# A change to a kernel

A Trainium2 kernel in Tile. Each change is traced through the code before it is run; then its result is given, and at the end why.

## The inputs

From the reference program:

~~~python
D_MODEL = 1024
BATCH = 1
SEQ = 1024
DEPTH = 1
DEC_BATCH = 1
DEC_SEQ = 32
PAST_LEN = 512
CHUNK = 64
N_META = 16
Q_BLOCK = 128
N_GROUPS = 4
GROUP_W = D_MODEL // N_GROUPS
HEAD_DIM = 64
N_HEADS = GROUP_W // HEAD_DIM
LRU_BLOCKS = 4
LRU_BW = GROUP_W // LRU_BLOCKS
LRU_C = 8.0
CONV_W = 4
D_FF = 2816
FFN_CONV = 3
ALPHA = (2.0 * DEPTH) ** 0.25
BETA_INIT = (8.0 * DEPTH) ** -0.25
LN_EPS = 1e-5
RMS_EPS = 1e-6
IN_SPLITS = (GROUP_W, GROUP_W,
             GROUP_W, GROUP_W, GROUP_W, N_HEADS,
             GROUP_W, GROUP_W, GROUP_W,
             GROUP_W, GROUP_W, GROUP_W, N_HEADS, N_HEADS, GROUP_W)
D_IN = 12 * GROUP_W + 3 * N_HEADS
STATE_NAMES = ('lru_conv', 'lru_h', 'fox_k', 'fox_v', 'fox_logf', 'sb_k', 'sb_v', 'dn_conv', 'dn_S', 'ffn_conv')
kernel_name = 'hybrid_streaming_encoder_step'
_first_inputs = setup_inputs
_narrow_inputs = setup_inputs
~~~

The reference program's inputs, by name, type and shape:

~~~text
x_prompt: float32 [1, 1024, 1024]
x_sample: float32 [1, 32, 1024]
state_lru_conv: float32 [1, 1, 3, 256]
state_lru_h: float32 [1, 1, 256]
cache_fox_k: float32 [1, 1, 512, 4, 64]
cache_fox_v: float32 [1, 1, 512, 4, 64]
cache_fox_logf: float32 [1, 1, 512, 4]
cache_sb_k: float32 [1, 1, 512, 4, 64]
cache_sb_v: float32 [1, 1, 512, 4, 64]
state_dn_conv: float32 [1, 1, 3, 768]
state_dn_S: float32 [1, 1, 4, 64, 64]
state_ffn_conv: float32 [1, 1, 2, 2816]
meta_tokens: float32 [16, 1024]
ln_in_g: float32 [1024]
ln_in_b: float32 [1024]
w_in: float32 [1, 1024, 3084]
b_in: float32 [1, 3084]
lru_conv_w: float32 [1, 4, 256]
lru_conv_b: float32 [1, 256]
lru_w_a: float32 [1, 4, 64, 64]
lru_b_a: float32 [1, 256]
lru_w_x: float32 [1, 4, 64, 64]
lru_b_x: float32 [1, 256]
lru_lambda: float32 [1, 256]
dn_conv_w: float32 [1, 4, 768]
dn_a_log: float32 [1, 4]
dn_dt_bias: float32 [1, 4]
dn_norm_g: float32 [1, 64]
grp_norm_g: float32 [1, 3, 256]
w_o: float32 [1, 1024, 1024]
ln1_g: float32 [1, 1024]
ln1_b: float32 [1, 1024]
ffn_w_in: float32 [1, 1024, 5632]
ffn_conv_w: float32 [1, 3, 2816]
ffn_conv_b: float32 [1, 2816]
ffn_w_out: float32 [1, 2816, 1024]
ln2_g: float32 [1, 1024]
ln2_b: float32 [1, 1024]
~~~

## The kernel

This version passes the check below. Parts that the changes do not touch are left out, as marked.

~~~python
import math
from contextlib import ExitStack, contextmanager
import concourse.bass as bass
import concourse.tile as tile
from concourse import mybir
F32 = mybir.dt.float32
F32R = mybir.dt.float32r
I32 = mybir.dt.int32
AF = mybir.ActivationFunctionType
OP = mybir.AluOpType
AX = mybir.AxisListType
P = 128
D = 1024
NS = 32
NM = 16
SEQ = 1024
T = NS + NM + SEQ
PAST = 512
NH = 4
HD = 64
DFF = 2816
NFT = DFF // P
ALPHA = 2.0 ** 0.25
LN_EPS = 1e-5
RMS_EPS = 1e-6
NEG = -1e30
UW = 1080
TB = [(0, 48)] + [(48 + 128 * i, 128) for i in range(8)]
CH = [(0, 304), (304, 384), (688, 384)]
CHTB = [(0, 1, 2), (3, 4, 5), (6, 7, 8)]
C_LRU_X, C_LRU_G = 0, 256
C_FQ, C_FK, C_FV, C_FF = 512, 768, 1024, 1280
C_SQ, C_SK, C_SV = 1284, 1540, 1796
C_DQ, C_DK, C_DV, C_DAB, C_DG = 2052, 2308, 2564, 2820, 2828
def AP(t, offset, ap):
    return bass.AP(tensor=t.tensor, offset=t.offset + offset, ap=ap)
class Gen:
    def __init__(self, tc, ins, outs, ctx):
        self.tc, self.nc, self.I, self.O, self.ctx = tc, tc.nc, ins, outs, ctx
        self.n = 0
        self.tab_users = []
        self.mmi, self.wide = 0, True
        tp = lambda name, bufs, **k: ctx.enter_context(tc.tile_pool(name=name, bufs=bufs, **k))
        self.cp = tp("cp", 1)
        self.up = tp("up", NU)
        self.wp = tp("wp", 2)
        self.tp = tp("tp", 2)
        self.hp = tp("hp", 1)
        self.pp = tp("pp", 2, space=bass.MemoryType.PSUM)
        self.banks, self.pq = None, None
        self.psum(6, 0)
        self.dp = tp("dp", 1, space=bass.MemoryType.DRAM)
    def nm(self, s):
        self.n += 1
        return f"{s}_{self.n}"
    def C(self, shape, name, dt=F32):
        return self.cp.tile(shape, dt, name=name, tag=name)
    def U(self, name="u", dt=F32, w=UW):
        t = self.up.tile([P, UW], dt, name=self.nm(name), tag="U")
        return t if w == UW else t[:, :w]
    def S(self, shape, tag, bufs=2, dt=F32):
        return self.tp.tile(shape, dt, name=self.nm(tag), tag=tag, bufs=bufs)
    def H(self, name, w=384, dt=F32):
        return self.hp.tile([P, 384], dt, name=self.nm(name), tag="h1", bufs=NH1)[:, :w]
    def S1(self, name, n=256):
        return self.tp.tile([P, 256], F32, name=self.nm(name), tag="s1", bufs=NS1)[:, :n]
    def psum(self, single, pairs):
        if self.banks:
            self.banks.close()
        self.banks = ExitStack()
        self.pq = self.banks.enter_context(self.tc.tile_pool(name=self.nm("pq"), bufs=2, space=bass.MemoryType.PSUM))
        self.nps, self.npw = single, pairs
    def PS(self, name="ps"):
        return self.pq.tile([P, 512], F32, name=self.nm(name), tag="ps", bufs=self.nps)
    def PW(self, name="pw"):
        return self.pq.tile([P, 2, 512], F32, name=self.nm(name), tag="pw", bufs=self.npw)
    def MM(self, name="mm"):
        self.mmi = (self.mmi + 1) % 8
        if self.wide and self.mmi >= 2:
            return self.PS()
        return self.pp.tile([P, 512], F32, name=self.nm(name), tag="mm", bufs=2)
    def act(self, out, in_, f, bias=0.0, scale=1.0, **k):
        if f == AF.Copy:
            return self.nc.scalar.activation(out, in_, f, scale=scale, **k)
        r = self.nc.scalar.activation(out, in_, f, bias=bias, scale=scale, **k)
        if f in TABLES["all"]:
            assert f in TABLES[self.tab], (f, self.tab)
            self.order(r.ins, self.tab_load)
            self.tab_users.append(r.ins)
        return r
    @contextmanager
    def first(self):
        p = self.tc.cur_priority
        self.tc.cur_priority = p - 100000
        yield
        self.tc.cur_priority = p + (self.tc.cur_priority - (p - 100000))
    def order(self, later, earlier):
        self.tc.add_manual_dep(later, earlier.name,
                               mybir.DependencyInfo(mybir.DependencyClass.NoSync, mybir.DependencyReason.DATA),
                               reason="activation table")
    def table(self, name):
        ld = self.nc.scalar.preload_act_table_set(name).ins
        for u in self.tab_users:
            self.order(ld, u)
        self.tab, self.tab_load, self.tab_users = name, ld, []
    def tt(self, out, a, b, op, eng=None):
        return (eng or self.nc.vector).tensor_tensor(out, a, b, op)
    def ts(self, out, a, s1, s2, op0, op1=None, eng=None):
        eng = eng or self.nc.vector
        if op1 is None:
            return eng.tensor_scalar(out, a, s1, None, op0)
        return eng.tensor_scalar(out, a, s1, s2, op0, op1)
    def stt(self, out, a, s, b, op0, op1, eng=None):
        return (eng or self.nc.vector).scalar_tensor_tensor(out, a, s, b, op0, op1)
    def mm(self, out, l, r, start, stop):
        return self.nc.tensor.matmul(out, l, r, start=start, stop=stop)
    def tr(self, out, in_):
        n = in_.shape[0]
        return self.nc.tensor.transpose(out, in_, self.ident[:n, :n])
    def rsqrt(self, out, v, tmp, eng=None):
        self.act(tmp, v, AF.Ln)
        self.act(out, tmp, AF.Exp, scale=-0.5)
        self.stt(tmp, out, 1.0, out, OP.mult, OP.mult, eng)
        self.tt(tmp, tmp, v, OP.mult, eng)
        self.ts(tmp, tmp, -0.5, 1.5, OP.mult, OP.add, eng)
        self.tt(out, out, tmp, OP.mult, eng)
    def rsqrt_s(self, out, v, tmp):
        nc = self.nc
        i = lambda a: a.bitcast(I32)
        self.ts(i(tmp), i(v), 1, None, OP.logical_shift_right)
        self.ts(i(out), i(tmp), -1.0, float(0x5f3759df), OP.mult, OP.add)
        for _ in range(3):
            self.stt(tmp, out, -0.5, out, OP.mult, OP.mult)
            self.tt(tmp, tmp, v, OP.mult)
            self.stt(out, tmp, 1.5, out, OP.add, OP.mult)
    def consts(self):
        nc, I = self.nc, self.I
# ... lines 138 to 174 left out
        def pack(rows, parts, extra=0):
            o, pos = 0, {}
            for i, (n_, off, k) in enumerate(parts):
                q[i % 2].dma_start(rows[o:o + k, :], seg(n_, off, k))
                pos[n_, off] = o
                o += k
            return o, pos
        n2, p2 = pack(r2, parts2)
        cf2 = self.C([P, n2], "cf2")
        ps = self.PS()
# ... lines 185 to 192 left out
        ps = self.PS()
# ... lines 194 to 198 left out
        ps = self.PS()
# ... lines 200 to 226 left out
        nc, I = self.nc, self.I
# ... lines 228 to 251 left out
    def normalise(self, x, n):
        nc = self.nc
        st = self.S([P, 2, 6], "bst", 3)
        for i in range(2):
            nc.vector.bn_stats(st[:n, i, :], x[:n, 512 * i:512 * i + 512])
        mv = self.S([P, 4], "bmv", 3)
        nc.vector.bn_aggr(mv[:n, 0:2], st[:n])
        self.ts(mv[:n, 1:2], mv[:n, 1:2], LN_EPS, None, OP.add)
        self.rsqrt_s(mv[:n, 2:3], mv[:n, 1:2], mv[:n, 3:4])
        self.ts(x[:n], x[:n], mv[:n, 0:1], mv[:n, 2:3], OP.subtract, OP.mult)
    def split_w(self, src, ap, n, m):
        nc = self.nc
        w = n * m
        st = self.wp.tile([P, 512], F32, name=self.nm("wst"), tag="wst", bufs=NWS)[:, :w]
        hi = self.wp.tile([P, 512], F32R, name=self.nm("whi"), tag="whi", bufs=NWH)[:, :w]
        lo = self.wp.tile([P, 512], F32R, name=self.nm("wlo"), tag="wlo", bufs=NWH)[:, :w]
        nc.sync.dma_start(st.rearrange("p (k m) -> p k m", k=n), ap)
        self.act(hi, st, AF.Copy)
        self.tt(lo, st, hi.bitcast(F32), OP.subtract, nc.gpsimd)
        return hi, lo
    def load_w(self, src, ld, row, nk, col):
        H, L = [], []
        for k0 in range(0, nk, 4):
            n = min(4, nk - k0)
            hi, lo = self.split_w(src, AP(src, (row + P * k0) * ld + col, [[ld, P], [P * ld, n], [1, P]]), n, P)
            for i in range(n):
                H.append(hi[:, P * i:P * i + P])
                L.append(lo[:, P * i:P * i + P])
        return H, L
    def load_rows(self, src, row, nk, c0, w, ld=D):
        H, L = [], []
        g = 512 // w
        for k0 in range(0, nk, g):
            n = min(g, nk - k0)
            hi, lo = self.split_w(src, AP(src, (row + P * k0) * ld + c0, [[ld, P], [P * ld, n], [1, w]]), n, w)
            for i in range(n):
                H.append(hi[:, w * i:w * i + w])
                L.append(lo[:, w * i:w * i + w])
        return H, L
    def proj_units(self, c, evac):
        wh, wl = self.load_w(self.I["w_in"], 3084, 0, 8, c)
        for ci, (c0, cw) in enumerate(CH):
            ps = self.MM()
            yield from self.dense_units(ps, wh, wl, self.hT[0], self.hT[1], c0, cw)
            evac(ps, ci, c0, cw)
    def dense_units(self, ps, whi, wlo, xh, xl, c0, cw):
        n = len(xh)
        for k in range(n):
            self.mm(ps[:, :cw], whi[k], xh[k][:, c0:c0 + cw], k == 0, False)
            self.mm(ps[:, :cw], whi[k], xl[k][:, c0:c0 + cw], False, False)
            self.mm(ps[:, :cw], wlo[k], xh[k][:, c0:c0 + cw], False, k == n - 1)
            if k % 2:
                yield
    def dense_chunk(self, *a):
        for _ in self.dense_units(*a):
            pass
    def proj(self, *a):
        for _ in self.proj_units(*a):
            pass
    def proj_t(self, key):
        for _ in self.proj_t_units(key):
            pass
    def fill(self, n):
        for _ in range(n):
            next(self.filler, None)
    def fillers(self):
        for key in "sf":
            yield from self.qk_units(key)
            yield from self.proj_t_units(key)
    def proj_t_units(self, key):
        nc, I, O = self.nc, self.I, self.O
        pieces = {"s": ((C_SV, 256),), "f": ((C_FV, 256),), "g": ((C_DG, 256), (C_DAB, 8), (C_FF, 4))}[key]
        w = sum(x[1] for x in pieces)
        if key == "g":
            hi, lo = [], []
            for half in range(2):
                h = self.U("wvh", F32R, 4 * w).rearrange("p (k m) -> p k m", k=4)
                l = self.U("wvl", F32R, 4 * w).rearrange("p (k m) -> p k m", k=4)
                for k in range(4):
                    st = self.wp.tile([P, 512], F32, name=self.nm("wst"), tag="wst", bufs=NWS)[:, :w]
# ... lines 332 to 341 left out
        dr = self.dp.tile([9, P, 256], F32, name="vd" + key, tag="vd" + key)
# ... lines 343 to 381 left out
    def evac_pad(self, dst, pad, ps, ci, c0, cw, bias=None, f=AF.Identity):
        b = 0.0 if bias is None else bias
        if ci == 0:
            self.act(dst[:, pad:pad + NS], ps[:, 0:NS], f, bias=b)
            self.act(dst[:, 2 * pad + NS:2 * pad + cw], ps[:, NS:cw], f, bias=b)
        else:
            self.act(dst[:, 2 * pad + c0:2 * pad + c0 + cw], ps[:, :cw], f, bias=b)
    def store_states1(self):
        nc, O = self.nc, self.O
        ps = self.PS()
        self.tr(ps[:52, :P], self.st1)
        r = self.S([52, P], "strow", 1)
        nc.vector.tensor_copy(r, ps[:52, :P])
        o = 0
        for name, k in (("s_lru_conv", 6), ("p_lru_conv", 6), ("s_lru_h", 2), ("p_lru_h", 2), ("s_dn_conv", 18),
                        ("p_dn_conv", 18)):
            nc.sync.dma_start(AP(O[name], 0, [[P, k], [1, P]]), r[o:o + k, :])
            o += k
    def store_states2(self):
        nc, O = self.nc, self.O
        ps = self.PS()
        self.tr(ps[:88, :P], self.st2)
        r = self.S([88, P], "strow", 1)
        nc.vector.tensor_copy(r, ps[:88, :P])
        nc.sync.dma_start(AP(O["s_ffn_conv"], 0, [[P, 44], [1, P]]), r[0:44, :])
        nc.sync.dma_start(AP(O["p_ffn_conv"], 0, [[P, 44], [1, P]]), r[44:88, :])
    def lru_params(self):
# ... lines 409 to 435 left out
        for f in range(2):
            for i, nme in enumerate(("lru_w_a", "lru_w_x")):
# ... lines 438 to 441 left out
                self.lru_bd[nme, f] = w
    def conv(self, xp, y, width, w, b, L):
        last = width - 1
        self.act(y[:, :L], xp[:, last:last + L], AF.Identity, bias=b, scale=w(last))
        for i in range(last):
            self.stt(y[:, :L], xp[:, i:i + L], w(i), y[:, :L], OP.mult, OP.add)
    def lru(self):
        nc = self.nc
        G3 = [(0, 359), (359, 358), (717, 358)]
        L = LP
        st = []
        for f in range(2):
            xp = self.U("lx")
            nc.gpsimd.tensor_copy(xp[:, 0:3], self.lru_st[:, f:6:2])
            nc.gpsimd.memset(xp[:, 35:38], 0.0)
            self.proj(C_LRU_X + P * f, lambda ps, ci, c0, cw: self.evac_pad(xp, 3, ps, ci, c0, cw, self.bin[P * f]))
            nc.gpsimd.tensor_copy(self.st1[:, f:6:2], xp[:, 32:35])
            nc.gpsimd.tensor_copy(self.st1[:, 6 + f:12:2], xp[:, 1075:1078])
            xa = self.U("xa")
            self.conv(xp, xa, 4, lambda i: self.lru_w[:, 2 * i + f:2 * i + f + 1], self.lru_cb[:, f:f + 1], L)
            tr_, ti = self.U("tr"), self.U("ti")
            for nme, t, b in (("lru_w_a", tr_, self.lru_hb[:, f:f + 1]), ("lru_w_x", ti, self.lru_hb[:, 2 + f:3 + f])):
# ... lines 464 to 475 left out
    def lru_scan(self):
        nc = self.nc
        L = LP
# ... lines 479 to 506 left out
        ps = self.PS()
# ... lines 508 to 517 left out
    def rms(self, i):
        t = self.C([P, 18], f"rms{i}")
        self.nc.vector.memset(t[:, 0:9], 1.0)
        self.rms_r[i] = t[:, 9:18]
        return t[:, 0:9], t[:, 9:18]
    def rms_done(self, v, r):
        tm = self.S([P, 9], "rmst", 2)
        self.ts(v, v, 1.0 / 256, RMS_EPS, OP.mult, OP.add)
        self.rsqrt_s(r, v, tm)
# ... lines 527 to 532 left out
        x, e, g, eg, el, hb, be, hb2 = (t[:, i] for i in range(8))
# ... lines 534 to 550 left out
        ps = self.PS()
# ... lines 552 to 563 left out
        ps = self.PS()
# ... lines 565 to 571 left out
    def dn_conv(self, idx):
        nc = self.nc
        L = LP
        xp = self.U("dx")
        nc.gpsimd.tensor_copy(xp[:, 0:3], self.dn_st[:, idx:18:6])
        nc.gpsimd.memset(xp[:, 35:38], 0.0)
        c = C_DQ + P * idx
        self.proj(c, lambda ps, ci, c0, cw: self.evac_pad(xp, 3, ps, ci, c0, cw, self.bin[c]))
        nc.gpsimd.tensor_copy(self.st1[:, 16 + idx:34:6], xp[:, 32:35])
        nc.gpsimd.tensor_copy(self.st1[:, 34 + idx:52:6], xp[:, 1075:1078])
        y = self.U("dy")
        self.conv(xp, y, 4, lambda i: self.dn_w[:, 6 * i + idx:6 * i + idx + 1], 0.0, L)
        th = xp
        self.act(th[:, :L], y[:, :L], AF.Tanh, scale=0.5)
        self.stt(y[:, :L], th[:, :L], 1.0, y[:, :L], OP.add, OP.mult)
        return y
    def dn_chunks(self, tb):
        return [(0, 32), (32, 16)] if tb == 0 else [(0, 64), (64, 64)]
    def dn_blocks(self, name, shape, width, dt=F32):
        per = 1024 // width
        pat = "p (b %s) -> p b %s" % ((" ".join("xyz"[:len(shape)]),) * 2)
        kw = dict(zip("xyz", shape))
        u = self.U(name, dt, 1024).rearrange(pat, b=per, **kw)
        return [u[:, j] for j in range(per)]
    def cols(self, y, tb):
        if tb == 0:
            return [(y[:, 0:32], 0, 32), (y[:, 35:51], 32, 16)]
        t0 = TB[tb][0] + 3
        return [(y[:, t0:t0 + P], 0, P)]
    def dn_norms(self, ys):
        nc = self.nc
        ps = self.PS()
# ... lines 604 to 636 left out
    def dn_blockwise(self, ys):
        self.dm, self.fT = {}, {}
        self.dn_decay(0, 0)
        for t in range(10):
            if t:
                self.dn_turn(t - 1)
                self.fill(1)
            if t < 9:
                self.dn_pre(t, ys)
            if t:
                self.dn_products(t - 1)
            self.fill(1)
    def dn_decay(self, tb, _):
        m, le = (self.m32, 32) if tb == 0 else (self.m64, 64)
        gm, dm = (self.S([P, 256], x, 2)[:, :4 * le].rearrange("p (h t) -> p h t", h=4) for x in ("gm", "dm"))
        leb = m[2][:, None, :].to_broadcast([P, 4, le])
        self.tt(gm, self.dn_g[:, tb, :, None].to_broadcast([P, 4, le]), leb, OP.mult, self.nc.gpsimd)
        self.dm[tb] = gm, dm, m, le, leb
    def dn_pre(self, tb, ys):
        nc = self.nc
        n = TB[tb][1]
        if tb == 1:
            self.md = self.U("md", F32, 1024).rearrange("p (u t) -> p u t", u=32)
        if tb % 4 == 1:
            self.KT += self.dn_blocks("kt", (4, 64), 256)
            self.VB += self.dn_blocks("vb", (4, 64), 256)
            self.qgT += self.dn_blocks("qg", (2, P), 256)
        if tb % 2 == 1:
            self.MA += self.dn_blocks("dnMA", (4, 2, 64), 512)
        gm, dm, m, le, leb = self.dm[tb]
        pa = [self.PS(), self.PS()]
        pd = pa[1][:, 256:256 + 4 * le]
        self.mm(pd, m[1], gm, True, True)
        for i in (1, 0, 2):
            for pr in range(2):
                o = 256 * (i % 2) + P * pr
                for a, r, w in self.cols(ys[i][pr], tb):
                    if w == P:
                        self.tr(pa[i // 2][:, o:o + P], a)
                    else:
                        self.mm(pa[i // 2][r:r + w, o:o + P], a, self.ident, True, True)
        h4 = lambda a: a.rearrange("p (h d) -> p h d", h=4)
        bc = lambda a: a[:, :, None].to_broadcast([n, 4, 64])
        wt = self.U("dw", F32, 768)
        self.fT[tb] = wt
        w = wt[:n].rearrange("p (i h d) -> p i h d", i=3, h=4)
        kp, qp = h4(pa[0][:n, 256:512]), h4(pa[0][:n, 0:256])
        ri = self.dn_ri
        for i, (src, f) in enumerate(((kp, ri[:n, tb, 2]), (qp, ri[:n, tb, 0]), (qp, ri[:n, tb, 3]))):
            self.tt(w[:, i], src, bc(f), OP.mult)
        self.tt(self.KT[tb][:n], kp, bc(ri[:n, tb, 1]), OP.mult)
        self.tt(self.VB[tb][:n], h4(pa[1][:n, 0:256]), bc(self.dn_hb2[:n, tb]), OP.mult)
        self.act(dm, pd.rearrange("p (h t) -> p h t", h=4), AF.Exp)
        self.tt(dm, dm, leb, OP.mult, nc.gpsimd)
        if tb < 8:
            self.dn_decay(tb + 1, ys)
    def dn_turn(self, tb):
        n = TB[tb][1]
        wt = self.fT[tb]
        w = wt[:n].rearrange("p (i c) -> p i c", i=3)
        pt = [self.PS(), self.PS()]
        for i, a in enumerate((w[:, 0], w[:, 1], self.KT[tb][:n].rearrange("p h d -> p (h d)"), w[:, 2])):
            for pr in range(2):
                b, s = (0, 2 * pr + i) if i < 2 else (1, 2 * (i - 2) + pr)
                self.tr(pt[b][:, P * s:P * s + n], a[:, P * pr:P * pr + P])
        fT = wt.rearrange("p (i t) -> p i t", i=6)
        v = [a.rearrange("p (i t) -> p i t", i=4) for a in pt]
        self.act(fT[:, 0:4, :n], v[0][:, :, :n], AF.Copy)
        self.act(fT[:, 4:6, :n], v[1][:, 0:2, :n], AF.Copy)
# ... lines 706 to 746 left out
    def dn_wu(self, tb, e, r64):
# ... lines 748 to 754 left out
        for i, x in enumerate((ke, vb)):
            for r in r64:
                for h in range(4):
                    o = 256 * i + 64 * h
                    self.mm(pu[r, o:o + 64], e(r, h), x[r, h, :], True, True)
        self.fill(1)
        h4 = lambda a: a.rearrange("p (h d) -> p h d", h=4)
        self.act(wb[:n], h4(pu[:n, 0:256]), AF.Copy)
        self.act(vb, h4(pu[:n, 256:512]), AF.Copy)
        gi = self.S1("gi").rearrange("p (c q d) -> p c q d", c=2, q=2)
        self.tt(gi, self.eye2[:, None, None, :].to_broadcast([P, 2, 2, 64]),
                self.dn_G[:, tb, :, :, None].to_broadcast([P, 2, 2, 64]), OP.mult, nc.gpsimd)
        pt = self.PS()
        for pr in range(2):
            self.tr(pt[:, P * pr:P * pr + n], wb[:n, 2 * pr:2 * pr + 2, :].rearrange("p h d -> p (h d)"))
        wv = pt[:, 0:256].rearrange("p (a t) -> p a t", a=2)
        nc.vector.tensor_copy(self.wT[tb][:, :, :n], wv[:, :, :n])
        self.fill(1)
        at = self.AT[tb]
        bs = wb.rearrange("p (c q) d -> p c q d", c=2)
# ... lines 775 to 783 left out
        for c in range(2):
            pv = pw[c].rearrange("p (i q d) -> p i q d", i=4, q=2)
            self.tt(at[:, c], gi[:, c], pv[:, 0], OP.subtract)
            self.act(bs[:, c], pv[:, 1], AF.Copy)
        self.fill(1)
    @property
    def AT(self):
        return [k.rearrange("p (c q) d -> p c q d", c=2) for k in self.KT]
# ... lines 792 to 804 left out
    def dn_solve(self):
# ... lines 806 to 814 left out
        for i in range(2):
            self.wT += self.dn_blocks("wt", (2, P), 256)
            self.WB += self.dn_blocks("wb", (4, 64), 256)
            us = slice(16 * i, 16 * i + 16)
# ... lines 819 to 826 left out
            for c in range(2):
# ... lines 828 to 831 left out
                self.act(y[rb], py[rb], AF.Copy, scale=-1.0)
                self.fill(1)
            for c in range(2):
                ra, rb = slice(64 * c, 64 * c + 32), slice(64 * c + 32, 64 * c + 64)
# ... lines 836 to 840 left out
    def dn_chain(self):
        nc, I = self.nc, self.I
# ... lines 843 to 846 left out
        S = ring[2]
# ... lines 848 to 850 left out
        for tb, (t0, n) in enumerate(TB):
            po = self.PS()
            vb = self.VB[tb]
            for ic, (c0, cn) in enumerate(self.dn_chunks(tb)):
                r = slice(c0, c0 + cn)
                if tb == 0 and ic == 1:
                    self.dn_store(S, "s_dn_S")
                    S = None
                Sn = ring[step % 3]
                step += 1
                with self.first():
# ... lines 862 to 866 left out
                    for e in range(2):
                        B = self.WB[tb][half[e], 2 * ic:2 * ic + 2]
                        if S is None:
                            nc.vector.tensor_copy(Sn[half[e], :, e, :], B)
                        else:
                            self.tt(Sn[half[e], :, e, :], pS[half[e]], B, OP.add)
                self.fill(1)
                if S is not None:
                    ws = self.PS()[:, 0:256]
# ... lines 876 to 878 left out
                    self.tt(vv, vv, ws[r], OP.subtract)
                    self.fill(1)
                for pr in range(2):
                    if S is not None:
# ... lines 883 to 887 left out
                S = Sn
# ... lines 889 to 893 left out
    def dn_out(self, tb, po):
# ... lines 895 to 899 left out
        on = self.S1("on")[:n]
# ... lines 901 to 907 left out
        self.tt(on, on, gt[:n], OP.mult, nc.gpsimd)
        pt = self.PS()
        for pr in range(2):
            self.tr(pt[:, P * pr:P * pr + n], on[:, P * pr:P * pr + P])
        c = self.S1("dncat").rearrange("p (a t) -> p a t", a=2)
        self.act(c[:, :, :n], pt[:, 0:256].rearrange("p (a t) -> p a t", a=2)[:, :, :n], AF.Copy, scale=self.dn_gnh)
        nc.sync.dma_start(self.catd[:, :, t0:t0 + n].rearrange("a p t -> p a t"), c[:, :, :n])
    def dn_store(self, S, name):
        for e in range(2):
            self.nc.sync.dma_start(AP(self.O[name], 4096 * e, [[64, 64], [8192, 2], [1, 64]]),
                                   S[64 * e:64 * e + 64, :, e, :])
    def qk_units(self, key):
# ... lines 920 to 923 left out
        for pr in range(2):
            for isk in range(2):
                dr = self.dp.tile([2, P, T], F32R, name=f"scr{key}{pr}{isk}", tag=f"scr{key}{pr}{isk}")
# ... lines 927 to 962 left out
    def fox_logf(self):
        nc, I, O = self.nc, self.I, self.O
# ... lines 965 to 994 left out
        self.nfd = self.dp.tile([4, T], F32, name="nfd", tag="nfd")
# ... lines 996 to 1007 left out
        nc.gpsimd.affine_select(self.selh, self.selh, pattern=[[1, P]], base=0, channel_multiplier=-32,
                                compare_op=OP.is_ge, fill=0.0)
        nc.gpsimd.affine_select(self.selh, self.selh, pattern=[[-1, P]], base=31, channel_multiplier=32,
                                compare_op=OP.is_ge, fill=0.0)
    def attn_consts(self):
        nc = self.nc
        jq = self.C([P, 32], "jq", I32)
        for h in range(4):
            nc.gpsimd.iota(jq[32 * h:32 * h + 32, :], pattern=[[1, 32]], base=0, channel_multiplier=-1)
        self.msk = {}
        for key, op in (("f", OP.is_gt), ("s", OP.is_ge)):
            m = self.C([P, 32], "msk" + key)
            self.ts(m, jq, 0.0, NEG, op, OP.mult)
            self.msk[key] = m
# ... lines 1022 to 1052 left out
    def attn_chunks(self, j):
        runs = [(0, j)] if j < 8 else [(0, 1), (2, 8)]
        return [(a, b, 32 if a == 0 else 48 + P * (a - 1), 48 + P * b) for a, b in runs]
    def scores(self, st, key, n, j, b, k0, k1):
        q, kh, kl = st
        z = self.PW().rearrange("p b c -> p (b c)")
        q0 = 32 if j == 0 else TB[j][0]
        w = k1 - k0
        m = self.mneg_r if key == "f" else self.mnegs_r
        for s in range(0, w, 512):
            e = min(s + 512, w)
            d0, d1 = max(s, q0 - k0), min(e, q0 - k0 + n)
            diag = b == j and d0 < d1
            self.mm(z[:n, s:e], q[:, q0:q0 + n], kh[:, k0 + s:k0 + e], True, False)
            self.mm(z[:n, s:e], q[:, q0:q0 + n], kl[:, k0 + s:k0 + e], False, not diag)
            if diag:
                self.mm(z[:n, d0:d1], self.identr[:n, :n], m[:n, d0 - (q0 - k0):d1 - (q0 - k0)], False, True)
        return z[:n, :w]
    def attn_row(self, key, h, j, blocks, n, V, ot):
        nc = self.nc
        vw = 65 if key == "f" else 64
        vs, vm, vt, _ = V
        x = self.PS()
        o = x[32:48, 256:256 + vw] if j == 0 else x[:, 256:256 + vw]
        self.tr(x[:16, 0:n], blocks[0])
        t0 = self.S([16, P], "pt0", 2)
        nc.vector.tensor_copy(t0[:, :n], x[:16, :n])
        pt = self.U("pt", F32, 1024).rearrange("p (b n) -> p b n", b=8) if j else None
        for a in range(1, j + 1, 4):
            g = min(4, j + 1 - a)
            ps = self.MM()
            for i in range(g):
                self.tr(ps[:, P * i:P * i + P], blocks[a + i])
            dst, src = pt[:, a - 1:a - 1 + g, :], ps[:, :P * g].rearrange("p (g n) -> p g n", n=P)
            if key == "f" and a == 1:
                self.act(dst, src, AF.Copy)
            else:
                nc.vector.tensor_copy(dst, src)
        self.mm(o, t0[:, :n], vm[:, h, :], True, j == 0)
        for kb in range(1, j + 1):
            self.mm(o, pt[:, kb - 1, :], vt[(kb - 1) // 4][:, (kb - 1) % 4, h, :], False, kb == j)
        dst = ot[j][32:48 if j == 0 else P, 64 * h:64 * h + 64] if j == 0 else ot[j][:, 64 * h:64 * h + 64]
        if key == "f":
            rc = self.S([P, 1], "rc", 2)
            rc = rc[32:48] if j == 0 else rc
            nc.vector.reciprocal(rc, o[:, 64:65])
            self.ts(dst, o[:, 0:64], rc, None, OP.mult)
        else:
            nc.vector.tensor_copy(dst, o)
    def attention(self):
        runs = [(key, h, j, c) for key in "sf" for h in range(4) for j in ROWS for c in reversed(self.attn_chunks(j))]
        half = len(runs) // 2
        heads = [i for i, (_, _, j, c) in enumerate(runs) if j == ROWS[0]]
        V, ot, st, rows = {}, {}, {}, {}
        stages = {"f": [self.fox_max, self.fox_exp], "s": [self.sb_log, self.sb_sum]}
        def open_(key):
            V[key] = v = self.load_v(key)
            ot[key] = [v[3]] + [u[:, b] for u in (self.U("ot", F32, 1024).rearrange("p (b d) -> p b d", b=4)
                                                  for _ in range(2)) for b in range(4)]
        def stack(i):
            key, h = runs[i][:2]
            nf = None
            if key == "f":
                nf = self.U("nfb", F32, T)
                self.nc.scalar.dma_start(nf[:, 32:T], AP(self.nfd, h * T + 32, [[0, P], [1, T - 32]]))
            st[key, h] = self.stacked(key, h), nf
        open_("s")
        stack(0)
        self.load_h()
        self.sample_attn("s", V["s"][0], ot["s"][0])
        fill = self.w_o_units("d", None)
        late = []
        for t in range(len(runs) + 7):
            if t == half - 8:
                open_("f")
            if t == half + 3:
                self.sample_attn("f", V["f"][0], ot["f"][0])
            if t + AHEAD in heads:
                stack(t + AHEAD)
            for s in (0, 1, 3):
                if not 0 <= t - s < len(runs):
                    continue
                key, h, j, c = runs[t - s]
                d = rows.setdefault((key, h, j), {})
                if not d:
                    d.update(st=st[key, h][0], nf=st[key, h][1], j=j, n=16 if j == 0 else P, blocks={}, carry=0.0)
                if s < 2:
                    stages[key][s](d, *c)
                    next(fill, None)
                elif c[0] == 0:
                    del rows[key, h, j]
                    self.attn_row(key, h, j, d["blocks"], d["n"], V[key], ot[key])
                    if (key, h, j) == ("s", 3, ROWS[-1]):
                        for _ in fill:
                            pass
                        fill = self.w_o_units("s", ot["s"])
                    if (key, h) == ("f", 3):
                        if j == ROWS[0]:
                            last = self.w_o_units("f", ot["f"])
                        late.append((t + 1, j))
            while late and late[0][0] <= t:
                j = late.pop(0)[1]
                if j == ROWS[-1]:
                    for _ in fill:
                        pass
                for _ in range(4):
                    next(last, None)
                i = ROWS.index(j)
                if i:
                    self.ln1_rows(ROWS[i - 1])
        for _ in last:
            pass
        self.ln1_rows(ROWS[-1])
    def row_blocks(self, a, b, p):
        out, o = {}, 0
        for kb in range(a, b + 1):
            w = 16 if kb == 0 else P
            out[kb] = p[:, o:o + w]
            o += w
        return out
    def fox_max(self, d, a, b, k0, k1):
        nc, n, j = self.nc, d["n"], d["j"]
        if b == j:
            d["s"], d["mx"] = self.U("s", F32, T), self.S([P, 3], "mx", 4)
        s, mx = d["s"], d["mx"]
        z = self.scores(d["st"], "f", n, j, b, k0, k1)
        i = 0 if b == j else 1
        nc.vector.tensor_tensor_reduce(s[:n, k0 - 32:k1 - 32], z, d["nf"][:n, k0:k1], 1.0, 2 * NEG, OP.add, OP.max,
                                       mx[:n, i:i + 1])
        if a == 0:
            nc.vector.tensor_reduce(mx[:n, 2:3], mx[:n, 0:i + 1], AX.X, OP.max, negate=True)
    def fox_exp(self, d, a, b, k0, k1):
        if a:
            return
        n, j = d["n"], d["j"]
        p = d["s"][:n, 0:16 + P * j]
        self.act(p, p, AF.Exp, bias=d["mx"][:n, 2:3])
        d["blocks"] = self.row_blocks(0, j, p)
    def softplus_log(self, z, e):
        self.ts(e, z, 40.0, None, OP.min)
        self.act(e, e, AF.Exp)
        self.act(e, e, AF.Ln, bias=1.0)
    def sb_probs(self, z, e, n, w, carry):
        self.tt(e, z, e, OP.max)
        self.nc.vector.tensor_tensor_scan(e[:, ::-1], self.ones[:n, 0:1].to_broadcast([n, w]), e[:, ::-1], carry,
                                          OP.mult, OP.add)
        c = self.S([P, 1], "sbc", 4)[:n]
        self.ts(c, e[:, 0:1], 1.0, None, OP.mult)
        self.tt(e, z, e, OP.subtract, self.nc.gpsimd)
        self.act(e, e, AF.Exp)
        return c
    def sb_log(self, d, a, b, k0, k1):
        p = self.scores(d["st"], "s", d["n"], d["j"], b, k0, k1)
        n, w = d["n"], k1 - k0
        z, e = self.U("sbz", F32, w)[:n], self.U("sbe", F32, w)[:n]
        self.act(z, p, AF.Copy)
        self.softplus_log(z, e)
        d[a] = z, e
    def sb_sum(self, d, a, b, k0, k1):
        z, e = d[a]
        d["carry"] = self.sb_probs(z, e, d["n"], k1 - k0, d["carry"])
        d["blocks"].update(self.row_blocks(a, b, e))
    def sample_attn(self, key, vs, o0):
        nc, I = self.nc, self.I
# ... lines 1217 to 1232 left out
        sm = self.qS[key]
        for h in range(4):
            pr, h2 = divmod(h, 2)
            r = slice(64 * h2, 64 * h2 + 64)
            o = slice(32 * h, 32 * h + 32)
            self.mm(z[o, 0:512], sm[r, 0, pr, :], kT[r, pr, :], True, key == "s")
            self.mm(z[o, 512:544], sm[r, 0, pr, :], sm[r, 1, pr, :], True, False)
        if key == "f":
            self.mm(z[:, 0:512], self.selh, self.nfs[:, 0:512], False, True)
            self.mm(z[:, 512:544], self.selh, self.nfs[:, 512:544], False, False)
        self.mm(z[:, 512:544], self.ident, self.msk[key], False, True)
        z = z[:, 0:544]
        if key == "f":
            p = self.U("psm", F32, 544)
            mx = self.S([P, 3], "mx", 4)
            nc.vector.tensor_reduce(mx[:, 0:1], z, AX.X, OP.max, negate=True)
            self.act(p, z, AF.Exp, bias=mx[:, 0:1])
        else:
            zs, p = self.U("sbz", F32, 544), self.U("sbe", F32, 544)
            self.act(zs, z, AF.Copy)
            self.softplus_log(zs, p)
            self.sb_probs(zs, p, P, 544, 0.0)
        ps = self.PS()
        for b in range(4):
            self.tr(ps[:, P * b:P * b + P], p[:, P * b:P * b + P])
        pt = self.U("pt", F32, 512).rearrange("p (b n) -> p b n", b=4)
        nc.scalar.copy(pt, ps.rearrange("p (b n) -> p b n", b=4))
        x = self.PS()
        self.tr(x[:32, :P], p[:, 512:544])
        pn = self.S([32, P], "pn", 1)
        nc.vector.tensor_copy(pn, x[:32, :P])
        po = self.PS()
        for h in range(4):
            o = po[0:32, vw * h:vw * h + vw]
            for b in range(4):
                self.mm(o, pt[:, b, 32 * h:32 * h + 32], vc[:, b, h, :], b == 0, False)
            self.mm(o, pn[:, 32 * h:32 * h + 32], vs[:, h, :], False, True)
        src = po[0:32, 0:4 * vw].rearrange("p (h d) -> p h d", h=4)
        dst = o0[0:32, :].rearrange("p (h d) -> p h d", h=4)
        if key == "f":
            rc = self.S([32, 4], "rcs", 1)
            nc.vector.reciprocal(rc[:, :, None], src[:, :, 64:65])
            self.tt(dst, src[:, :, 0:64], rc[:, :, None].to_broadcast([32, 4, 64]), OP.mult)
        else:
            nc.vector.tensor_copy(dst, src)
    def residual(self):
        nc = self.nc
        self.hd = self.dp.tile([9, P, D], F32, name="hd", tag="hd")
        w = self.w_o_weights("a")
        x = []
        for g in self.lru_o:
# ... lines 1284 to 1300 left out
    def load_h(self):
        self.h = [self.U("h", F32, D) for _ in range(9)]
        for tb, (t0, n) in enumerate(TB):
            self.nc.scalar.dma_start(self.h[tb][:n], self.hd[tb, :n])
    def w_o_weights(self, mixer):
        k0 = {"a": 0, "f": 2, "s": 4, "d": 6}[mixer]
        return [self.load_rows(self.I["w_o"], P * k0, 2, 512 * half, 512) for half in range(2)]
    def cat_rows(self, mixer, tb, ot=None):
        t0, n = TB[tb]
        x, hi, lo = (self.H(nme, 256, dt).rearrange("p (a t) -> p a t", a=2)[:, :, :n]
                     for nme, dt in (("cx", F32), ("chi", F32R), ("clo", F32R)))
        if ot is None:
            self.nc.sync.dma_start(x, self.catd[:, :, t0:t0 + n].rearrange("a p t -> p a t"))
# ... lines 1314 to 1322 left out
    def w_o_part(self, ps, x, w, n, k):
        a, b = x[0][k], x[1][k]
        self.mm(ps[:n], a, w[0][k], k == 0, False)
        self.mm(ps[:n], b, w[0][k], False, False)
        self.mm(ps[:n], a, w[1][k], False, k == 1)
    def w_o_product(self, x, w, n):
        ps = self.MM()
        for k in range(2):
            self.w_o_part(ps, x, w, n, k)
        return ps
    def w_o_units(self, mixer, ot):
        i = {"d": None, "f": 1, "s": 2}[mixer]
        w = self.w_o_weights(mixer)
        if ot is not None:
            v, r = self.rms(i)
            tm = self.C([P, 9], f"rmst{i}")
        x = None
        for o, tb in enumerate(ROWS):
            n = TB[tb][1]
            x = x or self.cat_rows(mixer, tb, ot)
            if ot is not None:
                sq = self.S1("aosq")[:n]
                c = slice(tb, tb + 1)
                self.act(sq, ot[tb][:n], AF.Square, accum_out=v[:n, c])
                self.ts(v[:n, c], v[:n, c], 1.0 / 256, RMS_EPS, OP.mult, OP.add)
                self.rsqrt(r[:n, c], v[:n, c], tm[:n, c])
            nx = self.cat_rows(mixer, ROWS[o + 1], ot) if o < 8 and mixer != "f" else None
            for half in range(2):
                ps = self.MM()
                for k in range(2):
                    self.w_o_part(ps, x, w[half], n, k)
                    if half + k < 2:
                        yield
                h = self.h[tb][:n, 512 * half:512 * half + 512]
                if ot is None:
                    self.tt(h, h, ps[:n], OP.add)
                else:
                    self.stt(h, ps[:n], r[:n, c], h, OP.mult, OP.add)
            x = nx
            yield
    def gain_tiles(self, name):
        out = []
        for c in "gb":
            t = self.U("gain", F32, D)
            self.nc.scalar.dma_start(t, AP(self.I[f"{name}_{c}"], 0, [[0, P], [1, D]]))
            out.append(t)
        return out
    def layer_norm(self, x, n, gains):
        self.normalise(x, n)
        self.tt(x[:n], x[:n], gains[0][:n], OP.mult)
        self.tt(x[:n], x[:n], gains[1][:n], OP.add, self.nc.gpsimd)
# ... lines 1374 to 1386 left out
    def ln1(self):
        nc = self.nc
        self.x1 = [[self.U("xh", F32R, T) for _ in range(8)], [self.U("xl", F32R, T) for _ in range(8)]]
        for ci, (c0, cw) in enumerate(CH):
            for f in range(8):
                ps = self.PS()
                o = 0
                for tb in CHTB[ci]:
                    n = TB[tb][1]
                    self.tr(ps[:, o:o + n], self.h[tb][:n, P * f:P * f + P])
                    o += n
                hs = self.H("hs", cw)
                self.act(hs, ps[:, :cw], AF.Identity, bias=self.ln1_c[:, 8 + f:9 + f], scale=self.ln1_c[:, f:f + 1])
                hi, lo = self.x1[0][f][:, c0:c0 + cw], self.x1[1][f][:, c0:c0 + cw]
                nc.vector.tensor_copy(hi, hs)
                self.tt(lo, hs, hi.bitcast(F32), OP.subtract, nc.gpsimd if f % 3 == 2 else nc.vector)
    def ln1_gains(self):
        gains = self.gain_tiles("ln1")
        for tb, (_, n) in enumerate(TB):
            h = self.h[tb][:n]
            self.tt(h, h, gains[0][:n], OP.mult)
            self.tt(h, h, gains[1][:n], OP.add, self.nc.gpsimd)
    def ffn_tile(self, f):
        nc, I = self.nc, self.I
        L = 1074
        xp = self.U("fx")
        nc.gpsimd.tensor_copy(xp[:, 0:2], self.ffn_state[:, f:44:22])
        nc.gpsimd.memset(xp[:, 34:36], 0.0)
        whi, wlo = self.load_w(I["ffn_w_in"], 2 * DFF, 0, 8, P * f)
        for ci, (c0, cw) in enumerate(CH):
            ps = self.MM()
            self.dense_chunk(ps, whi, wlo, self.x1[0], self.x1[1], c0, cw)
            self.evac_pad(xp, 2, ps, ci, c0, cw)
        nc.gpsimd.tensor_copy(self.st2[:, f:44:22], xp[:, 32:34])
        nc.gpsimd.tensor_copy(self.st2[:, 44 + f:88:22], xp[:, 1074:1076])
        y = self.U("fy")
        w = lambda i: self.ffn_w[:, 22 * i + f:22 * i + f + 1]
        self.ts(y[:, :L], xp[:, 0:L], w(0), self.ffn_b[:, f:f + 1], OP.mult, OP.add)
        self.stt(y[:, :L], xp[:, 1:1 + L], w(1), y[:, :L], OP.mult, OP.add)
        self.stt(y[:, :L], xp[:, 2:2 + L], w(2), y[:, :L], OP.mult, OP.add)
        self.act(xp[:, :L], y[:, :L], AF.Gelu_apprx_tanh)
        g = xp
        whi, wlo = self.load_w(I["ffn_w_in"], 2 * DFF, 0, 8, DFF + P * f)
        hi, lo = self.U("ah", F32R, T), self.U("al", F32R, T)
        for ci, (c0, cw) in enumerate(CH):
            ps = self.MM()
            self.dense_chunk(ps, whi, wlo, self.x1[0], self.x1[1], c0, cw)
            a = y[:, c0:c0 + cw]
            if ci == 0:
                self.tt(a[:, 0:NS], g[:, 0:NS], ps[:, 0:NS], OP.mult)
                self.tt(a[:, NS:cw], g[:, NS + 2:cw + 2], ps[:, NS:cw], OP.mult)
            else:
                self.tt(a, g[:, c0 + 2:c0 + cw + 2], ps[:, :cw], OP.mult)
            self.act(hi[:, c0:c0 + cw], a, AF.Copy)
            self.tt(lo[:, c0:c0 + cw], a, hi[:, c0:c0 + cw].bitcast(F32), OP.subtract, nc.gpsimd)
        return hi, lo
    def ffn_acc(self, tb, c0, wh, wl, acts, first):
        t0, n = TB[tb]
        m = len(acts)
        ps = self.MM()[:n, :256]
        for k, (xh, xl) in enumerate(acts):
# ... lines 1448 to 1456 left out
    def ffn_out(self, f0, acts, first):
        for c0 in range(0, D, 256):
            wh, wl = self.load_rows(self.I["ffn_w_out"], P * f0, len(acts), c0, 256)
            for tb in range(9):
                self.ffn_acc(tb, c0, wh, wl, acts, first)
    def ffn_last(self, f0, acts):
        quarters = range(0, D, 256)
        w = [self.load_rows(self.I["ffn_w_out"], P * f0, len(acts), c0, 256) for c0 in quarters]
        self.store_states2()
        gains = self.gain_tiles("ln2")
        for tb in range(9):
            for c0 in quarters:
                self.ffn_acc(tb, c0, *w[c0 // 256], acts, False)
            self.ln2(tb, gains)
    def ffn(self):
        f = 0
        for g, n in enumerate(FFN_GROUPS):
            acts = []
            f0 = f
            for i in range(n):
                acts.append(self.ffn_tile(f))
                f += 1
            if f < NFT:
                self.ffn_out(f0, acts, g == 0)
            else:
                self.ffn_last(f0, acts)
    def ln2(self, tb, gains):
        nc, O = self.nc, self.O
        y = self.h[tb]
        self.layer_norm(y, TB[tb][1], gains)
        if tb == 0:
            nc.sync.dma_start(AP(O["y_sample"], 0, [[D, NS], [1, D]]), y[:NS])
        else:
            nc.sync.dma_start(AP(O["y_prompt"], (tb - 1) * P * D, [[D, P], [1, D]]), y)
    def build(self):
        self.catd = self.dp.tile([2, P, T], F32, name="catd", tag="catd")
# ... lines 1493 to 1508 left out
        ys = [[self.dn_conv(2 * i + pr) for pr in range(2)] for i in range(3)]
        self.store_states1()
        self.wide = False
        self.filler = self.fillers()
        self.table(T_EXP)
        self.attn_consts()
        self.dn_norms(ys)
        self.dn_begin()
        self.dn_blockwise(ys)
        self.dn_solve()
        self.dn_solve0()
        self.dn_chain()
        self.fill(1000)
        self.fox_logf()
        self.psum(2, 2)
        self.attention()
        self.wide = True
        self.psum(6, 0)
        self.ln1()
        self.table(T_GELU)
        self.ln1_gains()
        self.ffn()
        self.banks.close()
AHEAD = 5
ROWS = [0, 8, 1, 7, 2, 6, 3, 5, 4]
NU, NH1, NS1, NWS, NWH = 35, 6, 3, 3, 4
LP = 1075
FFN_GROUPS = [4, 4, 4, 4, 4, 2]
TABLES = {"natural_log_exp_and_others": (AF.Exp, AF.Ln), "gelu_apprx_tanh_and_others": (AF.Tanh, AF.Gelu_apprx_tanh),
          "sqrt_and_others": (AF.Sqrt,), "all": (AF.Exp, AF.Ln, AF.Tanh, AF.Gelu_apprx_tanh, AF.Sqrt)}
T_EXP, T_GELU, T_SQRT = "natural_log_exp_and_others", "gelu_apprx_tanh_and_others", "sqrt_and_others"
_INS = ['x_prompt', 'x_sample', 'state_lru_conv', 'state_lru_h', 'cache_fox_k', 'cache_fox_v', 'cache_fox_logf',
        'cache_sb_k', 'cache_sb_v', 'state_dn_conv', 'state_dn_S', 'state_ffn_conv', 'meta_tokens', 'ln_in_g', 'ln_in_b',
        'w_in', 'b_in', 'lru_conv_w', 'lru_conv_b', 'lru_w_a', 'lru_b_a', 'lru_w_x', 'lru_b_x', 'lru_lambda', 'dn_conv_w',
        'dn_a_log', 'dn_dt_bias', 'dn_norm_g', 'grp_norm_g', 'w_o', 'ln1_g', 'ln1_b', 'ffn_w_in', 'ffn_conv_w',
        'ffn_conv_b', 'ffn_w_out', 'ln2_g', 'ln2_b']
def _state(pre, L):
    return [(pre + "lru_conv", (1, 1, 3, 256)), (pre + "lru_h", (1, 1, 256)), (pre + "fox_k", (1, 1, L, 4, 64)),
            (pre + "fox_v", (1, 1, L, 4, 64)), (pre + "fox_logf", (1, 1, L, 4)), (pre + "sb_k", (1, 1, L, 4, 64)),
            (pre + "sb_v", (1, 1, L, 4, 64)), (pre + "dn_conv", (1, 1, 3, 768)), (pre + "dn_S", (1, 1, 4, 64, 64)),
            (pre + "ffn_conv", (1, 1, 2, 2816))]
_OUTS = [("y_prompt", (1, 1024, 1024)), ("y_sample", (1, 32, 1024))] + _state("p_", 1040) + _state("s_", 32)
def kernel(**inputs):
    import numpy as np
    import concourse.bacc as bacc
    from concourse.bass_utils import run_bass_kernel_spmd
    nc = bacc.Bacc("TRN2", target_bir_lowering=False, num_devices=1)
    arrays, ins, outs = {}, {}, {}
    for name in _INS:
        a = np.ascontiguousarray(inputs[name])
        arrays["in_" + name] = a
        ins[name] = nc.dram_tensor("in_" + name, a.shape, mybir.dt.from_np(a.dtype), kind="ExternalInput").ap()
    for name, shape in _OUTS:
        outs[name] = nc.dram_tensor("out_" + name, shape, F32, kind="ExternalOutput").ap()
    with tile.TileContext(nc) as tc:
        with ExitStack() as ctx:
            Gen(tc, ins, outs, ctx).build()
# ... lines 1566 to 1568 left out
~~~

## The check

Each version is built for the chip and then run in the instruction-level simulator with its race detector on. The run must end, and the outputs must be finite and agree with the reference within bounds. A version can fail by a data race, a semaphore race, a deadlock, NaN or inf, wrong values, a read of memory that it has not written, or a refusal by the build. The simulator fills memory that was never written with NaN and refuses most reads of bytes that still belong to an earlier tile. Tile gives a tile its slot at its first write; tiles of one tag take their slots in the order in which the code first writes them, while other ready work may be reordered; a deadlock over slots is found when the kernel is built. The race detector takes semaphore waits and drains, with what follows from them, as order. Queue order serves between TensorE's matmuls and transposes, except in the row-tile case below; on another engine it does not order a compute instruction's write after an earlier compute instruction's read, whatever the distance. It also counts as data races, when nothing orders them, two engines on one PSUM bank and 32-partition quadrant, reads included; two matmuls from different row tiles of one tiling mode into one bank and quadrant; and two Pool instructions in which different Q7 cores both read or both write the same 16 partitions, the cores being counted from each operand's start partition. A wait on an engine's compute instruction covers its earlier compute instructions. Most reads of SBUF or PSUM bytes last written under another tensor's name are refused, padding included.

## Change 1, to the kernel above

~~~diff
--- before.py
+++ after.py
@@ -57,6 +57,9 @@
         return self.cp.tile(shape, dt, name=name, tag=name)
     def U(self, name="u", dt=F32, w=UW):
         t = self.up.tile([P, UW], dt, name=self.nm(name), tag="U")
+        return t if w == UW else t[:, :w]
+    def X(self, name="x", dt=F32, w=UW):
+        t = self.up.tile([P, UW], dt, name=self.nm(name), tag="X", bufs=2)
         return t if w == UW else t[:, :w]
     def S(self, shape, tag, bufs=2, dt=F32):
         return self.tp.tile(shape, dt, name=self.nm(tag), tag=tag, bufs=bufs)
@@ -677,7 +680,7 @@
                         self.mm(pa[i // 2][r:r + w, o:o + P], a, self.ident, True, True)
         h4 = lambda a: a.rearrange("p (h d) -> p h d", h=4)
         bc = lambda a: a[:, :, None].to_broadcast([n, 4, 64])
-        wt = self.U("dw", F32, 768)
+        wt = self.X("dw", F32, 768)
         self.fT[tb] = wt
         w = wt[:n].rearrange("p (i h d) -> p i h d", i=3, h=4)
         kp, qp = h4(pa[0][:n, 256:512]), h4(pa[0][:n, 0:256])
@@ -1077,7 +1080,7 @@
         self.tr(x[:16, 0:n], blocks[0])
         t0 = self.S([16, P], "pt0", 2)
         nc.vector.tensor_copy(t0[:, :n], x[:16, :n])
-        pt = self.U("pt", F32, 1024).rearrange("p (b n) -> p b n", b=8) if j else None
+        pt = self.X("pt", F32, 1024).rearrange("p (b n) -> p b n", b=8) if j else None
         for a in range(1, j + 1, 4):
             g = min(4, j + 1 - a)
             ps = self.MM()
@@ -1138,7 +1141,8 @@
                     d.update(st=st[key, h][0], nf=st[key, h][1], j=j, n=16 if j == 0 else P, blocks={}, carry=0.0)
                 if s < 2:
                     stages[key][s](d, *c)
-                    next(fill, None)
+                    for _ in range(s + (t % 4 == 0 and key == "f") * s):
+                        next(fill, None)
                 elif c[0] == 0:
                     del rows[key, h, j]
                     self.attn_row(key, h, j, d["blocks"], d["n"], V[key], ot[key])
@@ -1148,13 +1152,12 @@
                         fill = self.w_o_units("s", ot["s"])
                     if (key, h) == ("f", 3):
                         if j == ROWS[0]:
+                            for _ in fill:
+                                pass
                             last = self.w_o_units("f", ot["f"])
                         late.append((t + 1, j))
             while late and late[0][0] <= t:
                 j = late.pop(0)[1]
-                if j == ROWS[-1]:
-                    for _ in fill:
-                        pass
                 for _ in range(4):
                     next(last, None)
                 i = ROWS.index(j)
@@ -1255,7 +1258,7 @@
         ps = self.PS()
         for b in range(4):
             self.tr(ps[:, P * b:P * b + P], p[:, P * b:P * b + P])
-        pt = self.U("pt", F32, 512).rearrange("p (b n) -> p b n", b=4)
+        pt = self.X("pt", F32, 512).rearrange("p (b n) -> p b n", b=4)
         nc.scalar.copy(pt, ps.rearrange("p (b n) -> p b n", b=4))
         x = self.PS()
         self.tr(x[:32, :P], p[:, 512:544])
@@ -1409,7 +1412,7 @@
     def ffn_tile(self, f):
         nc, I = self.nc, self.I
         L = 1074
-        xp = self.U("fx")
+        xp = self.X("fx")
         nc.gpsimd.tensor_copy(xp[:, 0:2], self.ffn_state[:, f:44:22])
         nc.gpsimd.memset(xp[:, 34:36], 0.0)
         whi, wlo = self.load_w(I["ffn_w_in"], 2 * DFF, 0, 8, P * f)
@@ -1419,7 +1422,7 @@
             self.evac_pad(xp, 2, ps, ci, c0, cw)
         nc.gpsimd.tensor_copy(self.st2[:, f:44:22], xp[:, 32:34])
         nc.gpsimd.tensor_copy(self.st2[:, 44 + f:88:22], xp[:, 1074:1076])
-        y = self.U("fy")
+        y = self.X("fy")
         w = lambda i: self.ffn_w[:, 22 * i + f:22 * i + f + 1]
         self.ts(y[:, :L], xp[:, 0:L], w(0), self.ffn_b[:, f:f + 1], OP.mult, OP.add)
         self.stt(y[:, :L], xp[:, 1:1 + L], w(1), y[:, :L], OP.mult, OP.add)
@@ -1531,7 +1534,7 @@
         self.banks.close()
 AHEAD = 5
 ROWS = [0, 8, 1, 7, 2, 6, 3, 5, 4]
-NU, NH1, NS1, NWS, NWH = 35, 6, 3, 3, 4
+NU, NH1, NS1, NWS, NWH = 33, 6, 3, 3, 4
 LP = 1075
 FFN_GROUPS = [4, 4, 4, 4, 4, 2]
 TABLES = {"natural_log_exp_and_others": (AF.Exp, AF.Ln), "gelu_apprx_tanh_and_others": (AF.Tanh, AF.Gelu_apprx_tanh),
~~~

### Trace

1. The diff, hunk by hunk.
 - `X` is new: pool `up`, tag `"X"`, `bufs=2`, tiles `[P, UW]`.
 - `wt` in `dn_pre` moves from tag U to X.
 - `pt` in `attn_row` moves to X.
 - The `next(fill, None)` after each stage becomes a loop over `s + (t % 4 == 0 and key == "f") * s`.
 - The drain of `fill` moves from `j == ROWS[-1]` in the late loop to just before `last` is made.
 - `pt` in `sample_attn` moves to X.
 - `xp` and `y` in `ffn_tile` move to X.
 - `NU` goes from 35 to 33.

2. Space. A U tile is 1080 × 4 = 4320 bytes per partition, and so is an X tile. Before: 35 × 4320. Now: 33 × 4320 + 2 × 4320, the same sum. `bufs=` on a tile call is already used by `S` and `H`. All moved tiles were F32 and stay F32, so no operand changes dtype, memory or start partition.

3. Does X deadlock in `dn_blockwise`? Trip t runs `dn_turn(t - 1)`, `dn_pre(t, ys)`, `dn_products(t - 1)`.
 - t = 0 first-writes dw0.
 - t = 1 turns dw0, first-writes dw1, then runs products(0), the last printed place that can use dw0.
 - t = 2 turns dw1, and dw2 needs dw0's slot; products(0) was emitted before it and needs no later tile of X.
 - t = 8 has dw7 and dw8 live; t = 9 makes none.
 Two are live at most. `dn_products` is partly left out; the printed `fT` writes (six slots, of which `[:, 0:4]` and `[:, 4:6]`) are per-block values, while `qgT`, `KT`, `VB` and `MA` have their own blocks for later use. Nothing printed reads `fT` in the solve.

4. Does U fit 33 in that phase? Counting the U tiles made by the end of `dn_pre(7)`, written or not, without those of `dn_begin`: `hT` 16 (hi and lo of 8), `ys` 6, `kt` 2 (tb 1 and 5), `vb` 2, `qg` 2, `dnMA` 4 (tb 1, 3, 5, 7), `md` 1. That is 33. The old version then held dw6 and dw7 in U too. Now X holds those two, and U has 33 slots for the rest. In the solve `ys` is gone: 16 + 2 + 2 + 2 + 4 + 1 = 27, plus `wt` 2 and `wb` 2 makes 31, again without the tiles of `dn_begin`. What the unprinted lines of `dn_solve`, `dn_solve0`, `dn_chain` and the fillers take from U is not visible.

5. `attn_row` and `sample_attn`. Each `pt` is first-written after its transposes and last read by the matmuls `self.mm(o, pt[...])` of the same call. No second X tile is made in between, so one is live in program order and two slots give overlap. For j = 3, a = 1 writes blocks 0 to 2 and the reads are `kb - 1` = 0 to 2; for j = 8, a = 1 and 5 write 0 to 7. In `sample_attn` all four 128-column blocks are written and read. No read reaches a dw leftover.

6. U in attention, where `pt` was never live while another U tile was made, so the limit there really falls from 35 to 33. At t = 35, just after `stack(35 + 5)`, counting tiles made, written or not: `h` 9, `ot` 2 + 2, `vt` 2 + 2 taken as U tiles, making 17. Stacks, taking q, kh, kl as one tile each: 3 for ("s", 3), 3 + `nfb` for ("f", 0), making 24. In stage 0 of run 35: `sbe` of runs 35, 34, 33, 32 and of run 31, the first chunk of row 8 whose row ends with run 32 this trip, plus `sbz` of 35 and 34: 7. That is 31. At t = 43 the s tiles are gone and the f rows share one `s` for both chunks of row 8; `sample_attn("f")` adds `psm` and its unseen key and value tiles to about 21. `load_v` and `stacked` are partly left out, so the sum is not exact.

7. FFN. `x1` is 16, `h` 9, four acts pairs 8: 33 of 33. `ln1_gains` used 2 earlier, 27 in all, released by ops that need no FFN tile. Each `ffn_tile` takes xp(f), y(f): slots 0 and 1. xp(f+1) needs xp(f) released, whose last read is `g[:, c0 + 2:...]` at chunk 2 of the same tile; y(f+1) needs the `hi` and `lo` reads of y(f). Both lie earlier in code. Group 2's first `ah` needs group 1's acts released by `ffn_out`, which needs no new U. Last group: 25 + 4 + 2 gains = 31.

8. Are xp and y fully written? xp: 0:2, 2:34, 34:36, then 36:308, 308:692, 692:1076. Reads go to 2 + 1074 = 1076. y is written `:L` before any read. The `act` writes `xp[:, :L]` and g is read up to 1072 + 2 = 1074. Nothing is read under an older tile's name.

9. The pacing. s = 0 gives range(0); s = 1 gives 1, or 2 for key "f" with t divisible by 4. `w_o_units` yields 3 + 1 per row, 36 in all, and the 37th `next` ends it. Unit "d": trips t = 1 to 40 give 40, and it is drained at t = 42 anyway, when run 39 reaches stage 3. Unit "s" starts at t = 43 and ("f", 3, 0) is run 70, stage 3 at t = 73: 31 trips plus extras at 44, 48, ..., 72, eight, so 39. It is finished before the new drain, which then emits nothing.

10. Weights: could two `w_o_units` meet? One holds 2 halves × 2 pieces = 4 `whi` and 4 `wlo`, and NWH is 4. "s" begins only after "d" is drained. `last` first runs when (74, 0) is popped, after the drain at t = 73. So never two sets at once; the moved drain is earlier than the old one and is what secures this.

11. Does the removed drain lose an ordering? `ln1_rows(ROWS[i - 1])` needs every mixer added to that row of `h`. "d" ended at t = 42, "s" by t = 73, and `last` gives four yields per row before the previous row is normalised. `h` hazards between those adds are by tile access and are tracked. `ot["s"]` stays held until t = 73, included in step 6's kind of count.

12. Added instructions: none; only the emission order of fill work changes. The PSUM of its products comes from `MM` with `wide` False, two buffers, each evacuated within the unit or over one yield, with `attn_row` taking `MM` between: two live, as two buffers allow, and the scheduler may finish the held one because its matmuls need no further bank.

13. Weighing. No printed line reads wrong bytes, breaks an order or overfills a tag. The riskiest change is U at 33, which the FFN groups meet exactly; the count in step 7 closes that, with unseen U tiles in `dn_begin`, the solve or attention a remaining way to a deadlock. The forecast is that it passes.

Verdict before the run: it passes the check (chance of passing: 83 in 100).

### Result

The version passed the check.

## Why change 1 passed

A near version deadlocked:

~~~text
DeadlockException: Deadlock detected!
Tile wst_1606_8925 (needed by I-8928, InstDMACopy from kernel.py::271) is waiting for a slot of tag 'wst' of pool 'wp' (bufs=3); all of that tag's slots are held by wst_1597_8907, wst_1600_8913, wst_1603_8919.
Tile whi_1598_8908 (needed by I-8911, InstActivation from kernel.py::87) is waiting for a slot of tag 'whi' of pool 'wp' (bufs=4); all of that tag's slots are held by whi_1283_7723, whi_1286_7729, whi_1289_7735, whi_1292_7741.
Tile ps_1638_9050 (needed by I-9051, InstMatmult from kernel.py::122) is waiting for a slot of tag 'ps' of pool 'pq_839' (bufs=2); all of that tag's slots are held by ps_1621_8991, ps_1630_9034.
[cut]
~~~

From that version to this one:

~~~diff
--- before.py
+++ after.py
@@ -1142,5 +1142,5 @@
                 if s < 2:
                     stages[key][s](d, *c)
-                    if s:
+                    for _ in range(s + (t % 4 == 0 and key == "f") * s):
                         next(fill, None)
                 elif c[0] == 0:
@@ -1153,11 +1153,10 @@
                     if (key, h) == ("f", 3):
                         if j == ROWS[0]:
+                            for _ in fill:
+                                pass
                             last = self.w_o_units("f", ot["f"])
                         late.append((t + 1, j))
             while late and late[0][0] <= t:
                 j = late.pop(0)[1]
-                if j == ROWS[-1]:
-                    for _ in fill:
-                        pass
                 for _ in range(4):
                     next(last, None)
~~~

The tightest place is the weight slots. One `w_o_units` set fills tag `whi`: two halves of two pieces make four tiles, and `NWH` is 4. The code therefore requires the "s" unit to finish before `last` loads its set.

The unit has 36 yields, so the 37th `next` ends it. From t = 43 to t = 73 the loop `range(s + (t % 4 == 0 and key == "f") * s)` gives 31 plus 8, 39 in all. It ends at t = 72. The drain before `last = self.w_o_units("f", ot["f"])` then emits nothing, but would finish the unit if the pacing fell short.

The near version gave one `next` per stage 1: 31 by t = 73 and 32 at t = 74, eight rows of nine. Its drain stood under `j == ROWS[-1]`, reached at t = 83, whereas `last` started at t = 74. The message fits: `whi_1598_8908` waits on four tiles from `whi_1283_7723` on, likely the "s" set. Row nine's products, emitted later, likely stand behind f's in tag `mm`; the cut message does not show that link.

Before change 1, a `next` in both stages had ended the unit by then. Tile found the deadlock while building, so nothing reached a chip.

The trace in hindsight. The forecast was right. Steps 9 and 10 decided it: 39 calls against 37 needed, and four `whi` slots.

Step 10 is false where the moved drain "is what secures this": the pacing ends the unit at t = 72, so the drain is inert, as step 9 says itself. Step 11 is false in "stays held until t = 73": the last printed read of `ot["s"]` is in the 33rd `next`, emitted at t = 68. It is also false in "`d` ended at t = 42": one `next` a trip from t = 1 ends that unit at t = 37, and the drain at t = 42 emits nothing. Step 12 is false in "over one yield": the `ps` of half 0 is held over two yields before its evacuation, though one such tile and one of `attn_row` still make two.

Steps 3, 4 and 6 rested in part on left-out lines (`dn_products`, `dn_begin`, `load_v`, `stacked`, the fillers); the build settles that 33 U slots and two X slots suffice.

To carry over. When a change slows or moves calls to a generator that holds every slot of a tag, count its calls up to the point where the next user of that tag is first emitted, and check that it is exhausted or drained by then.
